# A change to a kernel

A Trainium2 kernel in raw Bass. Each change is traced through the code before it is run; then its result is given, and at the end why.

## The inputs

From the reference program:

~~~python
D_MODEL = 1024
BATCH = 1
SEQ = 256
DEPTH = 1
CHUNK = 64
N_META = 16
Q_BLOCK = 128
N_PAD = Q_BLOCK - N_META
PREFIX = N_PAD + N_META
MIX_WIDTH = D_MODEL
RET_HEADS = 4
RET_DV = (MIX_WIDTH // 2) // RET_HEADS
RET_DK = RET_DV // 2
FOX_HEADS = 8
FOX_DH = (MIX_WIDTH // 2) // FOX_HEADS
D_FF = 2816
CONV_W = 3
ROPE_BASE = 10000.0
EPS = 1e-6
NEG = -1e30
RET_QK = RET_HEADS * RET_DK
RET_V = RET_HEADS * RET_DV
FOX_W = FOX_HEADS * FOX_DH
SPLIT_POINTS = (RET_QK, 2 * RET_QK, 2 * RET_QK + RET_V, 2 * RET_QK + 2 * RET_V,
                2 * RET_QK + 2 * RET_V + FOX_W, 2 * RET_QK + 2 * RET_V + 2 * FOX_W,
                2 * RET_QK + 2 * RET_V + 3 * FOX_W)
IN_WIDTH = 2 * RET_QK + 2 * RET_V + 3 * FOX_W + FOX_HEADS
DEPTH_2 = 2
SB_HEADS = 8
SB_HEAD_DIM = 64
SB_WIDTH = SB_HEADS * SB_HEAD_DIM
CONV_CH = D_MODEL // 2
CONV_K = 31
NORM_EPS = 1e-6
LN_EPS = 1e-5
IN_SIZES = [SB_WIDTH, SB_WIDTH, SB_WIDTH, CONV_CH, CONV_CH, D_MODEL, D_MODEL]
def setup_inputs(seed=0):
    out = dict(first_inputs(seed))
    for name, value in second_inputs(seed + 1).items():
        if name != "x":
            out[name + "_2"] = value
    return out
def setup_inputs(seed=0):
    import zlib
    import numpy as np
    out = dict(_drawn_inputs(seed))
    spreads = {}
    factors = {'ret_norm_g': 5.411,
     'ffn_norm_g': 3.419,
     'conv_b': 5.02,
     'conv_b_2': 3.576,
     'conv_ln_b_2': 6.626}
    for name, (base, spread) in spreads.items():
        noise = np.random.default_rng([zlib.crc32(name.encode()), seed]).standard_normal(out[name].shape)
        drawn = base * np.exp(spread * noise) if base else spread * noise
        out[name] = __import__('jax').numpy.asarray(drawn.astype(out[name].dtype))
    for name, factor in factors.items():
        out[name] = (out[name] * factor).astype(out[name].dtype)
    return out
~~~

## The kernel

This version passes the check below. Parts that the changes do not touch are left out, as marked.

~~~python
from contextlib import ExitStack
import numpy as np
import concourse.bass as bass
from concourse import mybir
F32 = mybir.dt.float32
F32R = mybir.dt.float32r
ALU = mybir.AluOpType
ACT = mybir.ActivationFunctionType
P = 128
D = 1024
DC = D // P
SEQ, META = 256, 16
T = META + SEQ
# ... lines 14 to 17 left out
FOX_H, FOX_DH = 8, 64
SB_H, SB_DH = 8, 64
CONV_W, CONV_K = 3, 31
CC = 4
T_A, T_B = META - CONV_W + 1, META
PAD = 112
EPS, LN_EPS, NEG = 1e-6, 1e-5, -1e30
S8 = DC * P
HALF = FC // 2
S11 = HALF * P
BLK = [(0, 128), (128, 256), (256, 272)]
SB_AT = [0, 272, 416]
# ... lines 30 to 33 left out
RET_FROM = [0, 80, 208]
# ... lines 35 to 40 left out
N_UP, N_DN, N_WO, N_QKV1, N_MIX, N_AC = 11, 4, 2, 6, 9, 2
# ... lines 42 to 57 left out
for name, n in [("later", T), ("mask", FOXW), ("dist", RETW), ("cos", T), ("sin", T), ("prob", 2 * FOXW),
                ("probT", SBW), ("decay", 2 * RETW), ("csum", T), ("wff", DC * FOX_H), ("wffg", DC * FOX_H),
                ("fbias", 1), ("lf", 3 * FOX_H), ("mx", 8), ("nmx", 8), ("rsum", 8), ("rinv", 8)]:
# ... lines 61 to 81 left out
def tap_plan():
    plan, done, last, n = [], [0] * CC, [None] * CC, 0
    for s in range(4 * N_MIX):
        room = 0 if s < 2 else 4 if s < G_GLU else 6 if s % 2 == 0 or s <= SB_FROM else 4
        plan.append([])
        while room and min(done) < CONV_K:
            ready = [c for c in range(CC) if done[c] < CONV_K and s >= 2 * c + 2]
            c = min(ready, key=lambda c: (done[c], c))
            if not ready or (len(ready) == 1 and done[c] == CONV_K):
                break
            plan[-1].append((c, done[c], n, last[c]))
            last[c], done[c], n, room = n, done[c] + 1, n + 1, room - 1
    assert n == CC * CONV_K
    return plan
# ... lines 96 to 101 stand in the diff
def build(nc, hT, meta2, w8, w11, wff, fbias, prm_d, cst1_d, cst_d, outT):
    ctx = ExitStack()
    with ctx:
        def sb(name, shape, dt=F32):
            return ctx.enter_context(nc.sbuf_tensor(name, shape, dt))
        def sem(name):
            return ctx.enter_context(nc.semaphore(name))
        raw = sb("raw", [P, 4, S11])
        whi = sb("whi", [P, 4, S11], F32R)
        wlo = sb("wlo", [P, 4, S11], F32R)
        h = sb("h", [P, DC, T])
        xh = sb("xh", [P, DC, T], F32R)
        xl = sb("xl", [P, DC, T], F32R)
# ... lines 115 to 117 left out
        vT = sb("vT", [P, 3, 512])
# ... lines 119 to 121 left out
        m2 = sb("m2", [P, DC, META])
        acc = sb("acc", [P, T])
# ... lines 124 to 139 left out
        wff_s, wffg = (s1(x).rearrange("p (k n) -> p k n", k=DC) for x in ("wff", "wffg"))
        ff_s, fe_s, csum, fb_s = (s1(x)[0:FOX_H, :] for x in ("ff", "fe", "csum", "fbias"))
# ... lines 142 to 151 left out
        W = [ctx.enter_context(nc.psum_tensor(f"W{i}", [P, 512], F32)) for i in range(4)]
        X = [ctx.enter_context(nc.psum_tensor(f"X{i}", [P, 512], F32)) for i in range(4)]
        raw_landed = [sem(f"raw_landed{j}") for j in range(4)]
        hi_ready = [sem(f"hi_ready{j}") for j in range(4)]
        lo_ready = [sem(f"lo_ready{j}") for j in range(4)]
        mm_done = sem("mm_done")
        evac_done = sem("evac_done")
        xh_ready, xl_ready = sem("xh_ready"), sem("xl_ready")
        sq_ready, acc_done = sem("sq_ready"), sem("acc_done")
        acc_zero = sem("acc_zero")
        stat_mm, var_ready, sqrt_ready, r_ready = (sem(x) for x in ("stat_mm", "var_ready", "sqrt_ready", "r_ready"))
        conv_ready, act_ready = sem("conv_ready"), sem("act_ready")
# ... lines 164 to 170 stand in the diff
        wffg_ready, ff_mm, ff_step, ff_abs, ff_log, lt_mm, lf_ready, c_mm, c_ready = (
            sem(x) for x in ("wffg_ready", "ff_mm", "ff_step", "ff_abs", "ff_log", "lt_mm", "lf_ready", "c_mm", "c_ready"))
        vt_mm, vt_ready = sem("vt_mm"), sem("vt_ready")
        fl_mm, fl_max, fl_exp, fp_step, fp_ready, ft_mm, ft_ready, fo_mm, fo_hi, fo_lo, fl_step = (
            sem(x) for x in ("fl_mm", "fl_max", "fl_exp", "fp_step", "fp_ready", "ft_mm", "ft_ready", "fo_mm",
                             "fo_hi", "fo_lo", "fl_step"))
        rot_step, rot_ready = sem("rot_step"), sem("rot_ready")
        rs_mm, rd_ready, rs_ready, ro_mm, ro_copy, ro_sq, rv_mm, rvar_ready, rsqrt_ready, rn_step, rg_ready, ro_ready, ro_hi, ro_lo = (
            sem(x) for x in ("rs_mm", "rd_ready", "rs_ready", "ro_mm", "ro_copy", "ro_sq", "rv_mm", "rvar_ready",
                             "rsqrt_ready", "rn_step", "rg_ready", "ro_ready", "ro_hi", "ro_lo"))
        trans_done = sem("trans_done")
        glu_sig, u_ready, conv_step = (sem(x) for x in ("glu_sig", "u_ready", "conv_step"))
        v2_mm, v2_ready = sem("v2_mm"), sem("v2_ready")
        z_mm, soft_step, sp_step, keep_ready, cum_mm, arg_ready, attn_ready, o_mm, o_hi, o_lo = (
            sem(x) for x in ("z_mm", "soft_step", "sp_step", "keep_ready", "cum_mm", "arg_ready",
                             "attn_ready", "o_mm", "o_hi", "o_lo"))
        ln_step, ln_sum, ln_mm, ln_cent, ln_sq, ln_var, ln_sqrt, ln_rcp, ln_norm, ln_silu, s_hi, s_lo = (
            sem(x) for x in ("ln_step", "ln_sum", "ln_mm", "ln_cent", "ln_sq", "ln_var", "ln_sqrt", "ln_rcp", "ln_norm",
                             "ln_silu", "s_hi", "s_lo"))
        sig_ready, mix_ready, mix_hi, mix_lo = (
# ... lines 191 to 196 stand in the diff
        K8A, K8S, K11 = (S8, POOL_ALL), (S8, SHARED), (S11, SHARED)
        @block.sync
        def _(sp):
            def load(g, src, j, cols, first=False):
                if not first:
                    sp.wait_ge(hi_ready[j], g)
                    sp.wait_ge(lo_ready[j], g)
                sp.dma_start(raw[:, j, 0:cols], src).then_inc(raw_landed[j], 16)
            def slab8(n):
                return w8[bass.ds(n, 1), :, :].rearrange("a p c -> p (a c)")
            def slab11(n):
# ... lines 208 to 214 left out
            for i in range(DC // 2):
# ... lines 216 to 225 left out
            loads(N_WO, G_WO1, slab8, W8_WO1, S8)
            loads(N_UP, G_UP1, slab8, W8_UP1, S8)
            loads(N_DN, G_DN1, slab11, 0, S11)
            with sp.Fori(0, LAYERS) as l:
# ... lines 230 to 232 left out
                loads(N_MIX, g + L_MIX, slab8, n8 + W8_MIX, S8)
                loads(N_AC, g + L_AC, slab8, n8 + W8_AC, S8)
                loads(N_WO, g + L_WO, slab8, n8 + W8_WO, S8)
# ... lines 236 to 239 left out
            sp.wait_ge(out_ready, DC)
# ... lines 241 to 243 left out
        def _(pool):
            def lo(g, j, cols):
                pool.wait_ge(hi_ready[j], g + 1)
                pool.tensor_tensor(wlo[:, j, 0:cols], raw[:, j, 0:cols], whi[:, j, 0:cols].bitcast(F32),
                                   ALU.subtract).then_inc(lo_ready[j], 1)
# ... lines 249 to 256 left out
            los(N_WO, G_WO1, K8A)
            los(N_UP, G_UP1, K8S)
            los(N_DN, G_DN1, K11)
            with pool.Fori(0, LAYERS) as l:
# ... lines 261 to 263 left out
                los(N_MIX, g + L_MIX, K8A)
                los(N_AC, g + L_AC, K8A)
                los(N_WO, g + L_WO, K8S)
# ... lines 267 to 269 left out
        def _(act):
            def hi(g, j, cols, first=False):
                act.wait_ge(raw_landed[j], 16 * g + 16)
                if not first:
                    act.wait_ge(mm_done, 4 * g + j - 3)
                act.activation(whi[:, j, 0:cols], raw[:, j, 0:cols], ACT.Copy).then_inc(hi_ready[j], 1)
            def hi_ahead(g, j, own, nxt):
                dg, slot, cols, _ = ahead(j, own, nxt)
                hi(g + dg, slot, cols, first=isinstance(g, int) and g + dg == 0)
# ... lines 279 to 283 left out
            def split_x(p, m, t=0):
                act.activation(xh[:, bass.ds(m, 1), t:], h[:, bass.ds(m, 1), t:], ACT.Copy,
                               scale=prm[:, bass.ds(PRM_G + 8 * p + m, 1)]).then_inc(xh_ready, 1)
# ... lines 287 to 296 left out
                                act.wait_ge(conv_ready, c + 1)
                            else:
                                act.wait_ge(evac_done, 4 * (g + i) + j + 1)
                            act.activation(actv[:, b, t:], gate[:, b, 2 + t:T + 2], ACT.Silu).then_inc(act_ready, 1)
                        else:
                            act.wait_ge(prod_ready, FC * f + c + 1)
                            act.activation(ah[:, bass.ds(c, 1), t:], prod[:, b, t:], ACT.Copy).then_inc(ah_ready, 1)
                warm_up(ACT.Silu)
                with act.Fori(0, N_UP - 1) as i:
                    group(i, own, own)
                group(N_UP - 1, own, nxt)
# ... lines 308 to 315 stand in the diff
                        hi_ahead(g + i, j, K11, nxt)
                        if j % 2:
                            residual_tail(p, 2 * i + j // 2, j // 2, 4 * (g + i) + j + 1, t)
                act.preload_act_table_set("sqrt_and_others")
                with act.Fori(0, N_DN - 1) as i:
                    group(i, K11)
                group(N_DN - 1, nxt)
            def out_proj(g, p, own=K8S, t=0, rounded=0):
                act.preload_act_table_set("sqrt_and_others")
                for i in range(N_WO):
                    for j in range(4):
                        if 4 * i + j >= rounded:
                            hi_ahead(g + i, j, own, own if i < N_WO - 1 else K8S)
                        residual_tail(p, 4 * i + j, j % 2, 4 * (g + i) + j + 1, t)
            hi(0, 0, S8, first=True)
            act.wait_ge(prm_landed, 16)
            for m in range(DC):
                act.wait_ge(h_landed[m // 2], 16)
                split_x(0, m)
            for m in range(DC):
# ... lines 336 to 374 left out
            for s in range(4 * N_QKV1):
                if 0 <= s - FOX_FROM - 3 < FOX_H:
# ... lines 377 to 386 left out
                if 0 <= s - FOX_FROM - 1 < FOX_H:
# ... lines 388 to 401 left out
            for hd in range(1, RET_H):
                ret_sqrt(hd)
            act.wait_ge(evac_done, 4 * N_QKV1)
            act.activation(proj[:, RG:RG + 4, :], proj[:, RG:RG + 4, :], ACT.Silu).then_inc(rg_ready, 1)
            for hd in range(RET_H):
                act.wait_ge(ro_ready, hd + 1)
                act.activation(ah[:, hd, :], proj[:, RET_O + hd, :], ACT.Copy).then_inc(ro_hi, 1)
            out_proj(G_WO1, 1, K8A, T_A, rounded=1)
            sqrt_stat(1, T_A)
            ffn_up(G_UP1, 0, K8S, K11, conv=True)
            ffn_down(G_DN1, 2, K8S, T_B)
# ... lines 413 to 420 stand in the diff
                    n = 3 * (SB_H * l + hd)
                    act.wait_ge(z_mm, SB_H * l + hd + 1)
                    if hd:
                        act.wait_ge(keep_ready, SB_H * l + hd)
                    act.activation(soft, X[hd % 2][:, 0:SBW], ACT.Abs).then_inc(soft_step, 1)
                    act.wait_ge(soft_step, n + 1)
                    act.activation(soft, soft, ACT.Exp, scale=-1.0).then_inc(soft_step, 1)
                    act.wait_ge(soft_step, n + 2)
                    act.activation(soft, soft, ACT.Ln, bias=1.0).then_inc(soft_step, 1)
                def weights(hd):
                    act.wait_ge(arg_ready, SB_H * l + hd + 1)
# ... lines 432 to 435 left out
                for s in range(4 * N_MIX):
# ... lines 437 to 447 left out
                    if s == LN_FROM + 6:
                        act.wait_ge(ln_var, l + 1)
                        act.activation(acc[:, :], acc[:, :], ACT.Sqrt).then_inc(ln_sqrt, 1)
# ... lines 451 to 466 left out
                ga = g + N_MIX
                hi_ahead(ga, 0, K8A, K8A)
                act.wait_ge(evac_done, 4 * ga - DC)
                act.activation(proj[:, GSB:GSB + DC, :], proj[:, GSB:GSB + DC, :], ACT.Sigmoid).then_inc(sig_ready, 1)
                hi_ahead(ga, 1, K8A, K8A)
                act.wait_ge(evac_done, 4 * ga)
                act.activation(proj[:, GCV:GCV + DC, :], proj[:, GCV:GCV + DC, :], ACT.Sigmoid).then_inc(sig_ready, 1)
                hi_ahead(ga, 2, K8A, K8A)
                hi_ahead(ga, 3, K8A, K8A)
                for j in range(4):
                    hi_ahead(ga + 1, j, K8A, K8S)
                    for m in (2 * j, 2 * j + 1):
                        act.wait_ge(mix_ready, DC * l + m + 1)
                        act.activation(ah[:, DC + m, :], proj[:, GSB + m, :], ACT.Copy).then_inc(mix_hi, 1)
                out_proj(ga + N_AC, p)
# ... lines 482 to 493 left out
        def _(dve):
            def lo_ahead(g, j, own, nxt):
                dg, slot, cols, pools = ahead(j, own, nxt)
                if slot not in pools:
                    dve.wait_ge(hi_ready[slot], g + dg + 1)
                    dve.tensor_tensor(wlo[:, slot, 0:cols], raw[:, slot, 0:cols], whi[:, slot, 0:cols].bitcast(F32),
                                      ALU.subtract).then_inc(lo_ready[slot], 1)
            def norm_factor(p, t=0):
                dve.wait_ge(stat_mm, p + 1)
                dve.tensor_scalar(rinv[:, t:], X[3][:, t:T], 1.0 / D, EPS, ALU.mult, ALU.add).then_inc(var_ready, 1)
                dve.wait_ge(sqrt_ready, p + 1)
                dve.reciprocal(rinv[:, t:], rinv[:, t:]).then_inc(r_ready, 1)
            def scaled(out, bank, n, t=0):
# ... lines 507 to 513 stand in the diff
            def add_square(p, m, b, t=0, first=False):
                dve.wait_ge(sq_ready, 8 * p + m + 1)
                dve.wait_ge(acc_zero, p + 1)
                if not first:
                    dve.wait_ge(acc_done, 8 * p + m)
                dve.tensor_tensor(acc[:, t:], acc[:, t:], sq[:, b, t:], ALU.add).then_inc(acc_done, 1)
            def residual(p, m, b, bank, n, slabs, coef, t):
                dve.wait_ge(mm_done, n)
# ... lines 522 to 529 stand in the diff
                ta, tb = (T_A, T_B) if conv else (0, 0)
                def group(i, own, nxt):
                    for j in range(4):
                        b, c = j // 2, 2 * i + j // 2
                        n = 4 * (g + i) + j + 1
                        if j == 0:
                            dve.wait_ge(r_ready, p + 1)
                        if j % 2 == 0:
                            scaled(gate[:, b, 2 + ta:T + 2], j, n, ta).then_inc(evac_done, 1)
                        if j % 2 == 0 and conv:
                            dve.wait_ge(evac_done, n)
                            w = [prm[:, bass.ds(PRM_CW1 + CONV_W * c + k, 1)] for k in range(CONV_W)]
                            dve.tensor_scalar(actv[:, b, tb:], gate[:, b, tb:T], w[0], prm[:, bass.ds(PRM_CB1 + c, 1)],
                                              ALU.mult, ALU.add).then_inc(cv_step, 1)
                            dve.wait_ge(cv_step, 2 * c + 1)
                            dve.scalar_tensor_tensor(actv[:, b, tb:], gate[:, b, tb + 1:T + 1], w[1], actv[:, b, tb:],
                                                     ALU.mult, ALU.add).then_inc(cv_step, 1)
                            dve.wait_ge(cv_step, 2 * c + 2)
                            dve.scalar_tensor_tensor(gate[:, b, tb + 2:T + 2], gate[:, b, tb + 2:T + 2], w[2],
                                                     actv[:, b, tb:], ALU.mult, ALU.add).then_inc(conv_ready, 1)
                        if j % 2:
                            scaled(upv[:, tb:], j, n, tb).then_inc(evac_done, 1)
                            dve.wait_ge(evac_done, n)
                            dve.wait_ge(act_ready, FC * f + c + 1)
                            dve.tensor_tensor(prod[:, b, tb:], actv[:, b, tb:], upv[:, tb:], ALU.mult).then_inc(prod_ready, 1)
                        lo_ahead(g + i, j, own, nxt)
                        if j >= 2:
                            cc = 2 * i + j - 2
                            dve.wait_ge(ah_ready, FC * f + cc + 1)
                            dve.tensor_tensor(al[:, bass.ds(cc, 1), tb:], prod[:, j - 2, tb:],
                                              ah[:, bass.ds(cc, 1), tb:].bitcast(F32), ALU.subtract).then_inc(al_ready, 1)
# ... lines 561 to 566 left out
                        lo_ahead(g + i, j, K11, nxt)
                        if j % 2:
                            residual(p, 2 * i + j // 2, j // 2, j - 1, 4 * (g + i) + j + 1, 2, coef, t)
                clear_sum()
                with dve.Fori(0, N_DN - 1) as i:
                    group(i, K11)
                group(N_DN - 1, nxt)
            def out_proj(g, p, own=K8S, t=0):
                clear_sum()
                for i in range(N_WO):
                    for j in range(4):
# ... lines 578 to 583 stand in the diff
            dve.wait_ge(hi_ready[0], 1)
            dve.tensor_tensor(wlo[:, 0, 0:S8], raw[:, 0, 0:S8], whi[:, 0, 0:S8].bitcast(F32),
                              ALU.subtract).then_inc(lo_ready[0], 1)
            dve.wait_ge(prm_landed, 16)
            for m in range(DC):
                dve.wait_ge(h_landed[m // 2], 16)
                take_lo(0, m)
            dve.wait_ge(ff_landed, 32)
            for k in range(DC):
                dve.tensor_scalar(wffg[:, k, :], wff_s[:, k, :], prm[:, PRM_G + k:PRM_G + k + 1], None,
                                  ALU.mult).then_inc(wffg_ready, 1)
            for m in range(DC):
                add_square(0, m, m % 2, first=m == 0)
            def rows(b):
                return BLK[b][1] - BLK[b][0]
            def forget_gates():
                dve.wait_ge(ff_mm, 1)
                dve.tensor_tensor(ff_s, X[2][0:FOX_H, 0:T], rinv[0:FOX_H, :], ALU.mult).then_inc(ff_step, 1)
# ... lines 602 to 608 left out
            def forget_tokens():
                dve.wait_ge(lt_mm, 1)
                for b in range(3):
                    dve.tensor_scalar(lf_s[0:rows(b), FOX_H * b:FOX_H * b + FOX_H], X[2][0:rows(b), FOX_H * b:FOX_H * b + FOX_H],
                                      -1.0 / FOX_DH ** -0.5, None, ALU.mult).then_inc(lf_ready, 1)
            def fox_max(hd):
                dve.wait_ge(fl_mm, hd + 1)
                if hd == 0:
                    dve.wait_ge(zero_set, 2)
# ... lines 618 to 638 left out
            def values_on_tokens(k, b, bank):
                dve.wait_ge(vt_mm, k + 1)
                dve.tensor_copy(vT[0:rows(b), b, :], X[bank][0:rows(b), :]).then_inc(vt_ready, 1)
# ... lines 642 to 671 left out
            for s in range(4 * N_QKV1):
# ... lines 673 to 677 left out
                if s == FOX_FROM:
                    dve.wait_ge(c_mm, 1)
                    dve.tensor_copy(csum, X[2][0:FOX_H, 0:T]).then_inc(c_ready, 1)
                if 0 <= s - FOX_FROM - 2 < FOX_H:
                    fox_probs(s - FOX_FROM - 2)
                if 0 <= s - FOX_FROM - 1 < FOX_H:
# ... lines 684 to 707 left out
                if s == RET_T:
                    dve.wait_ge(fo_mm, FOX_H)
# ... lines 710 to 727 left out
            out_proj(G_WO1, 1, K8A, T_A)
            norm_factor(1, T_A)
            ffn_up(G_UP1, 0, 1, K8S, K11, conv=True)
            ffn_down(G_DN1, 2, K8S, 1.0, T_B)
            dve.wait_ge(m2_landed, 16)
            dve.tensor_copy(h[:, :, 0:META], m2[:, :, :]).then_inc(trans_done, 1)
            norm_factor(2, T_B)
            clear_sum()
            dve.wait_ge(r_ready, 3)
            for m in range(DC + 1):
                if m < DC:
                    dve.scalar_tensor_tensor(h[:, m, META:], h[:, m, META:], prm[:, PRM_G + 16 + m:PRM_G + 17 + m],
                                             rinv[:, META:], ALU.mult, ALU.mult).then_inc(trans_done, 1)
# ... lines 741 to 747 stand in the diff
            def mixer(g, l, p):
                def taps(s):
                    for c, k, own, before in TAPS[s]:
                        w = prm[:, bass.ds(PRM_CW2 + CC * CONV_K * l + CONV_K * c + k, 1)]
                        if k == 0:
                            dve.wait_ge(u_ready, CC * l + c + 1)
                            dve.tensor_scalar(y[:, c, :], u[:, c, 0:T], w, prm[:, bass.ds(PRM_CB2 + CC * l + c, 1)],
                                              ALU.mult, ALU.add).then_inc(conv_step, 1)
                        else:
                            dve.wait_ge(conv_step, CC * CONV_K * l + before + 1)
                            dve.scalar_tensor_tensor(y[:, c, :], u[:, c, k:k + T], w, y[:, c, :], ALU.mult,
# ... lines 759 to 776 left out
                ga = g + N_MIX
                for s in range(4 * N_MIX):
# ... lines 779 to 784 left out
                    if s == LN_FROM:
                        dve.wait_ge(conv_step, CC * CONV_K * (l + 1))
                        dve.tensor_tensor(acc[:, :], y[:, 0, :], y[:, 1, :], ALU.add).then_inc(ln_step, 1)
                        dve.tensor_tensor(sq[:, 0, :], y[:, 2, :], y[:, 3, :], ALU.add).then_inc(ln_step, 1)
                        dve.wait_ge(ln_step, 5 * l + 2)
                        dve.tensor_tensor(acc[:, :], acc[:, :], sq[:, 0, :], ALU.add).then_inc(ln_sum, 1)
# ... lines 791 to 796 left out
                    if s == LN_FROM + 4:
                        dve.wait_ge(ln_sq, CC * (l + 1))
                        dve.tensor_tensor(acc[:, :], u[:, 0, CONV_K - 1:], u[:, 1, CONV_K - 1:], ALU.add).then_inc(ln_step, 1)
                        dve.tensor_tensor(sq[:, 0, :], u[:, 2, CONV_K - 1:], u[:, 3, CONV_K - 1:], ALU.add).then_inc(ln_step, 1)
                        dve.wait_ge(ln_step, 5 * l + 5)
                        dve.tensor_tensor(acc[:, :], acc[:, :], sq[:, 0, :], ALU.add).then_inc(ln_sum, 1)
                    if s == LN_FROM + 6:
                        dve.wait_ge(ln_mm, 2 * l + 2)
                        dve.tensor_scalar(acc[:, :], X[3][:, 0:T], 1.0 / (CC * P), LN_EPS, ALU.mult, ALU.add).then_inc(ln_var, 1)
                    if s == LN_FROM + 7:
                        dve.wait_ge(ln_sqrt, l + 1)
                        dve.reciprocal(sq[:, 0, :], acc[:, :]).then_inc(ln_rcp, 1)
# ... lines 809 to 820 left out
                    elif s < G_QK and s % 2 == 0:
                        dve.wait_ge(mm_done, n)
                        dve.scalar_tensor_tensor(proj[:, QQ + (s - G_V) // 2, :], W[j][:, 0:T], SB_DH ** -0.5, rinv[:, :],
# ... lines 824 to 828 left out
                    if G_V + 1 < s <= G_V + 4:
                        b = s - G_V - 2
                        dve.wait_ge(v2_mm, 3 * l + b + 1)
                        dve.tensor_copy(vT[0:rows(b), b, :], X[1 + b][0:rows(b), :]).then_inc(v2_ready, 1)
# ... lines 833 to 835 left out
                def attn_gate(j):
                    for m in (2 * j, 2 * j + 1):
                        dve.wait_ge(mm_done, 4 * ga + j + 1)
                        dve.wait_ge(sig_ready, 2 * l + 1)
                        ins = dve.tensor_tensor(proj[:, GSB + m, :], W[m % 4][:, 0:T], proj[:, GSB + m, :], ALU.mult)
                    ins.then_inc(evac_done, 1)
# ... lines 842 to 846 left out
                gb = ga + 1
                for j in range(4):
                    lo_ahead(gb, j, K8A, K8S)
                    for m in (2 * j, 2 * j + 1):
                        dve.wait_ge(mm_done, 4 * gb + j + 1)
                        dve.wait_ge(sig_ready, 2 * l + 2)
                        ins = dve.tensor_tensor(proj[:, GCV + m, :], W[m % 4][:, 0:T], proj[:, GCV + m, :], ALU.mult)
                    ins.then_inc(evac_done, 1)
# ... lines 855 to 858 left out
                    for m in (2 * j, 2 * j + 1):
                        dve.wait_ge(mix_hi, DC * l + m + 1)
                        dve.tensor_tensor(al[:, DC + m, :], proj[:, GSB + m, :], ah[:, DC + m, :].bitcast(F32),
                                          ALU.subtract).then_inc(mix_lo, 1)
                out_proj(ga + N_AC, p)
# ... lines 864 to 876 left out
            for m in range(DC):
# ... lines 878 to 880 left out
        def _(pe):
            def emptied(n):
                if not (isinstance(n, int) and n <= 0):
                    pe.wait_ge(evac_done, n)
            def slab(g, j, rhs, out, at=0, start=True, stop=True, each=None):
                pe.wait_ge(lo_ready[j], g + 1)
                for k, (mh, ml) in enumerate(rhs):
                    if each is not None and k >= each[2]:
                        pe.wait_ge(each[0], each[1] + k - each[2] + 1)
                    w = slice((at + k) * P, (at + k + 1) * P)
                    pe.matmul(out, whi[:, j, w], mh, start=start and k == 0, stop=False, skip_group_check=True)
                    pe.matmul(out, whi[:, j, w], ml, start=False, stop=False, skip_group_check=True)
                    ins = pe.matmul(out, wlo[:, j, w], mh, start=False, stop=stop and k == len(rhs) - 1,
                                    skip_group_check=True)
                return ins
            def x_rhs(t=0):
                return [(xh[:, k, t:], xl[:, k, t:]) for k in range(DC)]
            def a_rhs(t=0):
                return [(ah[:, k, t:], al[:, k, t:]) for k in range(FC)]
            X_RHS, A_RHS = x_rhs(), a_rhs()
            def stat(p, t=0):
                pe.wait_ge(acc_done, 8 * p + 8)
                pe.matmul(X[3][:, t:T], ones, acc[:, t:], start=True, stop=True, skip_group_check=True).then_inc(stat_mm, 1)
# ... lines 904 to 915 stand in the diff
                        project(g + i, j, x_rhs(t), t=t)
            def ffn_down(g, f, t=0):
                def group(i, first=False):
                    for j in range(4):
                        half = j % 2
                        if half == 0:
                            emptied(4 * (g + i) + j - 3)
                        slab(g + i, j, a_rhs(t)[half * HALF:(half + 1) * HALF], W[j - half][:, t:T], start=half == 0,
                             stop=half == 1, each=(al_ready, FC * f + half * HALF, 0) if first and j < 2 else None).then_inc(mm_done, 1)
                group(0, first=True)
# ... lines 926 to 935 stand in the diff
                a, e = BLK[b]
                if b < 2:
                    return pe.transpose(out[:, P * c:P * c + P], src[:, a:e], ident)
                return mm(out[0:16, P * c:P * c + P], src[:, a:e], ident, c == 0)
            def forget_logits():
                pe.wait_ge(wffg_ready, DC)
                for k in range(DC):
                    pe.wait_ge(h_landed[k // 2], 16)
                    ins = mm(X[2][0:FOX_H, 0:T], wffg[:, k, :], h[:, k, :], k == 0)
                ins.then_inc(ff_mm, 1)
            def forget_turn():
                pe.wait_ge(ff_step, 3)
                for b, (a, e) in enumerate(BLK):
                    ins = mm(X[2][0:e - a, FOX_H * b:FOX_H * b + FOX_H], ff_s[:, a:e], ident[0:FOX_H, 0:FOX_H], b == 0)
                ins.then_inc(lt_mm, 1)
            def forget_sums():
                pe.wait_ge(lf_ready, 3)
                pe.wait_ge(c1_landed, 16)
                for b, (a, e) in enumerate(BLK):
                    ins = mm(X[2][0:FOX_H, a:T], lf_s[0:e - a, FOX_H * b:FOX_H * b + FOX_H], later[0:e - a, 0:T - a], b == 0)
                ins.then_inc(c_mm, 1)
            def fox_logits(hd):
                c, p0 = hd // 2, 64 * (hd % 2)
                if hd == 0:
                    pe.wait_ge(vt_ready, 3)
                    pe.wait_ge(c_ready, 1)
                else:
                    pe.wait_ge(fl_max, hd)
                pe.wait_ge(evac_done, FK + 2 * c + 1)
                q, k = proj[p0:p0 + 64, FQ + 2 * c, :], proj[p0:p0 + 64, FK + 2 * c, :]
                def bias(out, b, m):
                    return mm(out, ident[0:FOX_H, hd:hd + 1].to_broadcast([FOX_H, m]), csum[:, 0:BLK[b][1]], False)
                mm(X[0][:, 0:128], q[:, 0:128], k[:, 0:128], True)
                mm(X[0][:, 128:384], q[:, 128:256], k[:, 0:256], False)
                bias(X[0][:, 0:128], 0, P)
                bias(X[0][:, 128:384], 1, P)
                mm(X[1][0:16, 0:T], q[:, 256:T], k[:, 0:T], True)
                bias(X[1][0:16, 0:T], 2, 16).then_inc(fl_mm, 1)
            def fox_turn(hd):
# ... lines 975 to 983 left out
                mm(X[2][0:16, 416:432], pb[0:16, 640:656], ident[0:16, 0:16], True).then_inc(ft_mm, 1)
            def fox_values(hd):
# ... lines 986 to 989 left out
                for b in range(3):
                    r = BLK[b][1] - BLK[b][0]
                    ins = mm(X[3][p0:p0 + 64, BLK[b][0]:T], vT[0:r, b, 64 * hd:64 * hd + 64],
                             probT[0:r, SB_AT[b]:SB_AT[b] + T - BLK[b][0]], b == 0)
                ins.then_inc(fo_mm, 1)
            def ret_scores(hd):
                pe.wait_ge(rot_ready, 4)
                if hd == 0:
                    pe.wait_ge(fl_max, FOX_H)
# ... lines 999 to 1003 left out
                for b in range(3):
# ... lines 1005 to 1007 left out
                    for half in range(2):
                        ins = mm(X[min(b, 1)][0:e - a, at:at + w], proj[p0:p0 + 32, ROTK + half, a:e],
                                 proj[p0:p0 + 32, ROTQ + half, RET_FROM[b]:T], b < 2 and half == 0)
                ins.then_inc(rs_mm, 1)
            def ret_values(hd):
                pe.wait_ge(rs_ready, 3 * hd + 3)
                if hd == 0:
                    pe.wait_ge(vt_ready, 6)
                else:
                    pe.wait_ge(ro_sq, hd)
                for b in range(3):
                    r = BLK[b][1] - BLK[b][0]
                    ins = mm(X[2][:, RET_FROM[b]:T], vT[0:r, b, P * hd:P * hd + P],
                             decay[0:r, hd % 2, RET_AT[b]:RET_AT[b] + T - RET_FROM[b]], b == 0)
                ins.then_inc(ro_mm, 1)
            def ret_sums(hd):
                pe.wait_ge(ro_sq, hd + 1)
# ... lines 1025 to 1030 stand in the diff
                    pe.wait_ge(cst_landed, 16)
                    stat(0)
                    forget_logits()
                if s == 4:
                    forget_turn()
                if s == 5:
                    pe.wait_ge(evac_done, FV + CC)
                    for b, bank in enumerate((0, 1, 3)):
                        for c in range(CC):
                            ins = turn(X[bank], c, proj[:, FV + c, :], b)
                        ins.then_inc(vt_mm, 1)
# ... lines 1042 to 1053 stand in the diff
                    pe.wait_ge(fo_lo, CC)
                    pe.wait_ge(rs_ready, 6)
                    for b, bank in enumerate((2, 3, 0)):
                        for c in range(CC):
                            ins = turn(X[bank], c, proj[:, RV + c, :], b)
                        ins.then_inc(vt_mm, 1)
                if RET_S <= s < RET_S + 2:
                    ret_scores(s - RET_S)
                if s >= RET_V:
                    ret_values(s - RET_V)
                if RET_V <= s < RET_V + 2:
# ... lines 1065 to 1070 left out
            fox, ret = a_rhs(T_A)[CC:DC], a_rhs(T_A)[0:CC]
            for j in range(4):
                emptied(4 * G_WO1 + j - 3)
                slab(G_WO1, j, fox, W[j][:, T_A:T], stop=False)
            for j in range(4):
                slab(G_WO1, j, ret, W[j][:, T_A:T], at=CC, start=False,
                     each=(ro_lo, 0, 0) if j == 0 else None).then_inc(mm_done, 1)
            for j in range(4):
                project(G_WO1 + 1, j, fox + ret, t=T_A)
            ffn_up(G_UP1, 1, T_A, T_B)
            ffn_down(G_DN1, 0, T_B)
            stat(2, T_B)
            def mixer(g, l):
                def scores(hd):
# ... lines 1085 to 1090 left out
                    for b in range(3):
                        a, w = P * b, T - P * b
                        ins = mm(X[bank][:, SB_AT[b]:SB_AT[b] + w], kpad[p0:p0 + 64, c, a:a + P],
                                 proj[p0:p0 + 64, QQ + c, a:T], b == 0)
                    ins.then_inc(z_mm, 1)
                def sums(hd):
                    bank = hd % 2
                    pe.wait_ge(keep_ready, SB_H * l + hd + 1)
                    for b in range(3):
                        for jb in range(b, 3):
                            r = BLK[jb][1] - BLK[jb][0]
                            w = T - P * jb
                            ins = mm(X[bank][:, SB_AT[b] + P * (jb - b):SB_AT[b] + P * (jb - b) + w],
                                     (trige if jb == b else ones)[0:r, :], keep[0:r, SB_AT[jb]:SB_AT[jb] + w], False)
                    ins.then_inc(cum_mm, 1)
                def values(hd):
# ... lines 1107 to 1111 left out
                        pe.wait_ge(o_lo, CC * l + c)
                    for b in range(3):
                        r = BLK[b][1] - BLK[b][0]
                        ins = mm(X[2][p0:p0 + 64, P * b:T], vT[0:r, b, 64 * hd:64 * hd + 64],
                                 attn[0:r, SB_AT[b]:SB_AT[b] + T - P * b], b == 0)
                    ins.then_inc(o_mm, 1)
                def channel_sums(k):
                    pe.wait_ge(ln_sum, 2 * l + k)
                    mm(X[3][:, 0:T], ones, acc[:, :], True).then_inc(ln_mm, 1)
                def branch(ga, j, rhs):
                    emptied(4 * ga + j - 1)
# ... lines 1123 to 1132 stand in the diff
                            for c in range(CC):
                                ins = turn(X[1 + b], c, proj[:, VV + c, :], b)
                            ins.then_inc(v2_mm, 1)
                    hd, late = divmod(s - SB_FROM, 2)
                    if not late and 2 <= hd < SB_H + 2:
                        values(hd - 2)
                    if not late and 1 <= hd < SB_H + 1:
                        sums(hd - 1)
                    if not late and 0 <= hd < SB_H:
                        scores(hd)
                    if s == LN_FROM + 1:
                        channel_sums(1)
                    if s == LN_FROM + 5:
                        channel_sums(2)
                ga = g + N_MIX
                pe.wait_ge(o_lo, CC * l + CC)
                for j in range(4):
                    branch(ga, j, A_RHS[0:CC])
# ... lines 1151 to 1157 stand in the diff
                ffn_down(g + L_DNA, 1 + 2 * l)
                mixer(g + L_MIX, l)
                ffn_up(g + L_UPB, p + 1)
                ffn_down(g + L_DNB, 2 + 2 * l)
            stat(3 + 3 * LAYERS)
def tiles(w, cols):
    k = w.shape[0] // P
    return w[:, cols].reshape(k, P, P).transpose(1, 0, 2).reshape(P, k * P)
def chunk_cols(start, n):
    return [np.arange(start + P * c, start + P * c + P) for c in range(n)]
def interleaved(a, b):
# ... lines 1169 to 1172 left out
def down_slabs(w):
    return [tiles(w[half * HALF * P:(half + 1) * HALF * P], c) for c in chunk_cols(0, DC) for half in range(2)]
def branch_slabs(w):
    cols = chunk_cols(0, DC)
# ... lines 1177 to 1204 left out
def kernel(**inputs):
# ... lines 1206 to 1213 left out
    s8 += [tiles(w_out, c) for c in chunk_cols(0, DC)]
    s8 += [tiles(a["w_up"][0], c) for c in interleaved(chunk_cols(0, FC), chunk_cols(FF, FC))]
    s11 = down_slabs(a["w_down"][0])
    for l in range(LAYERS):
        for f in ("ffn1", "ffn2"):
            up = [tiles(w, c) for c in chunk_cols(0, FC) for w in (a[f + "_w_gate_2"][l], a[f + "_w_up_2"][l])]
            if f == "ffn2":
# ... lines 1221 to 1225 left out
                s8 += [tiles(a["w_out_2"][l], c) for c in chunk_cols(0, DC)]
# ... lines 1227 to 1239 left out
    arrays = {
        "hT": np.concatenate([a["meta_tokens"], a["x"][0]], 0).T.reshape(DC, P, T).transpose(1, 0, 2),
        "meta2": a["meta_2"].T.reshape(DC, P, META).transpose(1, 0, 2),
        "w8": np.stack(s8),
        "w11": np.stack(s11),
        "wff": w_in[:, at[7]:].reshape(DC, P, 8).transpose(1, 0, 2),
        "fbias": a["fox_forget_b"].reshape(FOX_H, 1),
# ... lines 1247 to 1254 left out
    out = nc.dram_tensor("out_0", (P, DC, SEQ), F32, kind="ExternalOutput").ap()
# ... lines 1256 to 1259 left out
~~~

## The check

Each version is built for the chip and then run in the instruction-level simulator with its race detector on. The run must end, and the outputs must be finite and agree with the reference within bounds. A version can fail by a data race, a semaphore race, a deadlock, NaN or inf, wrong values, a read of memory that it has not written, or a refusal by the build. The simulator fills memory that was never written with NaN and refuses most reads of bytes that still belong to an earlier tile.

## Change 1, to the kernel above

~~~diff
--- before.py
+++ after.py
@@ -96,6 +96,7 @@
 TAPS = tap_plan()
 FOX_FROM = 7
 RET_S, RET_T, RET_V = 18, 20, 21
+WARM_UP = 6
 FV, FQ, FK, RQ, RK, RV, RG = 0, 4, 5, 12, 14, 16, 20
 ROTQ, ROTK, RET_O, RET_VAR = 0, 2, 12, 4
 VV, QQ, GSB, GCV = 0, 4, 8, 16
@@ -164,7 +165,7 @@
         up_ready, prod_ready = sem("up_ready"), sem("prod_ready")
         ah_ready, al_ready = sem("ah_ready"), sem("al_ready")
         cv_step = sem("cv_step")
-        zero_set = sem("zero_set")
+        zero_set, warm_set = sem("zero_set"), sem("warm_set")
         h_landed = [sem(f"h_landed{i}") for i in range(DC // 2)]
         prm_landed, cst_landed, c1_landed, m2_landed, ff_landed = (
             sem(x) for x in ("prm_landed", "cst_landed", "c1_landed", "m2_landed", "ff_landed"))
@@ -191,6 +192,8 @@
             sem(x) for x in ("sig_ready", "mix_ready", "mix_hi", "mix_lo"))
         out_ready, out_sent = sem("out_ready"), sem("out_sent")
         block = ctx.enter_context(nc.Block())
+        def split_base(p):
+            return 8 * p if isinstance(p, int) and p <= 2 else 8 * p - 8
         POOL_ALL, SHARED = (0, 1, 2, 3), (0, 2)
         def ahead(j, own, nxt):
             return (0, 3, *own) if j == 0 else (1, j - 1, *nxt)
@@ -308,8 +311,9 @@
             def residual_tail(p, m, b, n, t):
                 act.wait_ge(acc_done, 8 * p + m - 1)
                 act.wait_ge(evac_done, n)
-                split_x(p, m, t)
                 square(p, m, b, t)
+                if not (isinstance(p, int) and p == 2):
+                    split_x(p, m, t)
             def ffn_down(g, p, nxt, t=0):
                 def group(i, nxt):
                     for j in range(4):
@@ -413,8 +417,9 @@
             sqrt_stat(2, T_B)
             for m in range(DC):
                 act.wait_ge(trans_done, m + 2)
+                split_x(3, m)
+            for m in range(DC):
                 act.wait_ge(acc_done, 8 * 3 + m - 1)
-                split_x(3, m)
                 square(3, m, m % 2)
             def mixer(g, l, p):
                 def soften(hd):
@@ -507,7 +512,7 @@
                 dve.wait_ge(mm_done, n)
                 return dve.tensor_tensor(out, W[bank][:, t:T], rinv[:, t:], ALU.mult)
             def take_lo(p, m, t=0):
-                dve.wait_ge(xh_ready, 8 * p + m + 1)
+                dve.wait_ge(xh_ready, split_base(p) + m + 1)
                 dve.scalar_tensor_tensor(xl[:, bass.ds(m, 1), t:], h[:, bass.ds(m, 1), t:],
                                          prm[:, bass.ds(PRM_G + 8 * p + m, 1)],
                                          xh[:, bass.ds(m, 1), t:].bitcast(F32), ALU.mult, ALU.subtract).then_inc(xl_ready, 1)
@@ -522,8 +527,9 @@
                 dve.scalar_tensor_tensor(h[:, bass.ds(m, 1), t:], W[bank][:, t:T], coef, h[:, bass.ds(m, 1), t:],
                                          ALU.mult, ALU.add).then_inc(evac_done, slabs)
                 dve.wait_ge(evac_done, n)
-                take_lo(p, m, t)
                 add_square(p, m, b, t)
+                if not (isinstance(p, int) and p == 2):
+                    take_lo(p, m, t)
             def clear_sum():
                 dve.memset(acc[:, :], 0.0).then_inc(acc_zero, 1)
             def ffn_up(g, f, p, own, nxt, conv=False):
@@ -578,6 +584,7 @@
                         lo_ahead(g + i, j, own, own if i < N_WO - 1 else K8S)
                         residual(p, 4 * i + j, j % 2, j, 4 * (g + i) + j + 1, 1, 1.0, t)
             dve.memset(warm[:, :], 0.0)
+            dve.memset(vT[:, 0, :], 0.0).then_inc(warm_set, 1)
             clear_sum()
             dve.memset(s1("mx"), 0.0).then_inc(zero_set, 1)
             dve.memset(s1("rsum"), 1.0).then_inc(zero_set, 1)
@@ -741,7 +748,8 @@
                 if m:
                     dve.wait_ge(trans_done, m + 1)
                     take_lo(3, m - 1)
-                    add_square(3, m - 1, (m - 1) % 2)
+            for m in range(DC):
+                add_square(3, m, m % 2)
             dve.memset(kpad[:, :, T:], 0.0).then_inc(zero_set, 1)
             dve.memset(u[:, :, 0:CONV_K - 1], 0.0).then_inc(zero_set, 1)
             dve.wait_ge(zero_set, 4)
@@ -904,12 +912,27 @@
             def project(g, j, rhs, each=None, behind=3, t=0):
                 emptied(4 * g + j - behind)
                 slab(g, j, rhs, W[j][:, t:T], each=each).then_inc(mm_done, 1)
+            def first_pair(g, rhss, each, behind=(3, 3), t=(0, 0)):
+                for j in range(2):
+                    emptied(4 * g + j - behind[j])
+                    pe.wait_ge(lo_ready[j], g + 1)
+                for k in range(DC):
+                    pe.wait_ge(each[0], each[1] + k + 1)
+                    w = slice(k * P, k * P + P)
+                    for j in range(2):
+                        mh, ml = rhss[j][k]
+                        out = W[j][:, t[j]:T]
+                        pe.matmul(out, whi[:, j, w], mh, start=k == 0, stop=False, skip_group_check=True)
+                        pe.matmul(out, whi[:, j, w], ml, start=False, stop=False, skip_group_check=True)
+                        ins = pe.matmul(out, wlo[:, j, w], mh, start=False, stop=k == DC - 1, skip_group_check=True)
+                        if k == DC - 1:
+                            ins.then_inc(mm_done, 1)
             def ffn_up(g, p, ta=0, tb=0):
-                for j in range(4):
+                first_pair(g, (x_rhs(ta), x_rhs(tb)), (xl_ready, split_base(p)), t=(ta, tb))
+                stat(p, ta)
+                for j in range(2, 4):
                     t = tb if j % 2 else ta
-                    project(g, j, x_rhs(t), each=(xl_ready, 8 * p, 0) if j == 0 else None, t=t)
-                    if j == 0:
-                        stat(p, ta)
+                    project(g, j, x_rhs(t), t=t)
                 with pe.Fori(1, N_UP) as i:
                     for j in range(4):
                         t = tb if j % 2 else ta
@@ -926,10 +949,9 @@
                 with pe.Fori(1, N_DN) as i:
                     group(i)
             def out_proj(g, rhs, ready, behind=(3, 3, 3, 3)):
-                for i in range(N_WO):
-                    for j in range(4):
-                        project(g + i, j, rhs, each=ready if i == 0 and j == 0 else None,
-                                behind=3 if i else behind[j])
+                first_pair(g, (rhs, rhs), ready, behind)
+                for n in range(2, 4 * N_WO):
+                    project(g + n // 4, n % 4, rhs, behind=behind[n] if n < 4 else 3)
             def mm(out, lhsT, rhs, start):
                 return pe.matmul(out, lhsT, rhs, start=start, stop=True, skip_group_check=True)
             def turn(out, c, src, b):
@@ -1025,6 +1047,9 @@
                 if hd:
                     pe.wait_ge(rvar_ready, hd)
                 mm(X[3][:, 0:T], ones, sq[:, hd % 2, :], True).then_inc(rv_mm, 1)
+            pe.wait_ge(warm_set, 1)
+            for _ in range(WARM_UP):
+                mm(X[0][:, 0:T], vT[:, 0, 0:P], vT[:, 0, 0:T], True)
             for s in range(4 * N_QKV1):
                 project(s // 4, s % 4, X_RHS, each=(xl_ready, 0, 0) if s == 0 else None)
                 if s == 2:
@@ -1042,12 +1067,12 @@
                 if s == FOX_FROM - 1:
                     forget_sums()
                 hd = s - FOX_FROM
+                if 0 <= hd < FOX_H:
+                    fox_logits(hd)
                 if 0 <= hd - 3 < FOX_H:
                     fox_values(hd - 3)
                 if 0 <= hd - 2 < FOX_H:
                     fox_turn(hd - 2)
-                if 0 <= hd < FOX_H:
-                    fox_logits(hd)
                 if s == RET_T:
                     pe.wait_ge(evac_done, RV + CC)
                     pe.wait_ge(ft_ready, 2 * FOX_H)
@@ -1123,10 +1148,10 @@
                     for half in range(2):
                         ins = slab(ga, j, rhs, W[(2 * j + half) % 4][:, 0:T], at=CC * half)
                     ins.then_inc(mm_done, 1)
-                for s in range(4 * N_MIX):
-                    project(g + s // 4, s % 4, X_RHS, each=(xl_ready, 8 * (4 + 3 * l), 0) if s == 0 else None)
-                    if s == 0:
-                        stat(4 + 3 * l)
+                first_pair(g, (X_RHS, X_RHS), (xl_ready, split_base(4 + 3 * l)))
+                stat(4 + 3 * l)
+                for s in range(2, 4 * N_MIX):
+                    project(g + s // 4, s % 4, X_RHS)
                     if s == G_V + 1:
                         pe.wait_ge(evac_done, 4 * g + G_V)
                         for b in range(3):
@@ -1151,7 +1176,7 @@
                 pe.wait_ge(s_lo, CC * l + CC)
                 for j in range(4):
                     branch(ga + 1, j, A_RHS[CC:2 * CC])
-                out_proj(ga + N_AC, A_RHS[DC:2 * DC], (mix_lo, DC * l, 0), behind=(1, 2, 2, 3))
+                out_proj(ga + N_AC, A_RHS[DC:2 * DC], (mix_lo, DC * l), behind=(1, 2, 2, 3))
             with pe.Fori(0, LAYERS) as l:
                 g, p = G_LAYER + PER_LAYER * l, 4 + 3 * l
                 ffn_up(g + L_UPA, p - 1)
~~~

### Trace

1. Hunks in order.
   - `WARM_UP = 6` is a constant; `warm_set` is one new semaphore.
   - `split_base(p)` is the new base for `xh_ready`/`xl_ready`.
   - ACT `residual_tail`: square before split, and no split for pass 2.
   - ACT pass 3: all splits first, then all squares.
   - DVE `take_lo` uses `split_base`; `residual` does `add_square` first and skips `take_lo` for pass 2.
   - DVE memset of `vT[:, 0, :]`; in DVE pass 3 the squares get their own loop.
   - PE `first_pair` interleaves W[0] and W[1]; `ffn_up`, `out_proj` and the mixer use it, and `stat` moves behind slab 1.
   - Six warm-up matmuls into X[0]; `fox_logits(hd)` moves ahead of `fox_values(hd-3)` and `fox_turn(hd-2)`.
   - The mixer's `out_proj` passes a two-element `ready`.

2. Split counts. Passes run 0, 1, 2, 3, then 4+3l and on. Pass 2 no longer increments `xh_ready` or `xl_ready`. Pass 0 covers 1..8, pass 1 covers 9..16, pass 3 covers 17..24, pass 4 covers 25..32. `split_base(0)=0`, `(1)=8`, `(3)=16`, and for the expression 4+3l it gives 24+24l. At l=0 the mixer waits for 25..32, and `ffn_up(g + L_UPA, p - 1)` has p-1=3+3l, base 16, waiting for 17..24. At l=1, p-1=6 gives 40: passes 0, 1, 3, 4, 5 come before it, five times eight. The counts agree. The skip test needs a Python int equal to 2, which only `ffn_down(G_DN1, 2, ...)` supplies, on both engines.

3. Does anything read pass 2's xh or xl? After it PE issues only `stat(2, T_B)`, which reads `acc`; the next reader is pass 3's `ffn_up`, after new splits. Could `split_x(3, m)` overwrite xh while the first FFN's up matmuls still read it? ACT waits `trans_done` m+2, which DVE raises after the pass 2 residuals, whose `mm_done` waits cover every earlier matmul. The Trainium skill's TensorE page states that MATMULs complete in program order, so that closes it.

4. Residual order. DVE: evacuate, `add_square(m)` waiting `sq_ready` 8p+m+1, then `take_lo(m)`. ACT: wait `acc_done` 8p+m-1, wait `evac_done` n, square, split. For m=0 of pass 1, ACT needs `acc_done` 7, already past; for m=2 it needs 9, given by DVE's `add_square(1,0)`. At m=7 it needs 14, from `add_square(1,5)`. No opposite wait arises. From m=2 on within a pass, the sq slot m%2 was last read by the add for m-2, which the ACT wait covers.

5. Pass 3. DVE m=0 raises `trans_done` to 2; m=1 raises it to 3, waits for 2, and `take_lo(3,0)` waits `xh_ready` 17. ACT's first split waits `trans_done` 2 and gives 17. The last trip, m=8, waits 9 and `xh_ready` 24; ACT's m=7 split waits 9. Then ACT square 0 waits `acc_done` 23 and square 1 waits 24, both reached by pass 2; square 2 waits 25. DVE `add_square(3,0)` waits `sq_ready` 25, `acc_zero` 4 and `acc_done` 24. The clears printed are the initial one, `out_proj`, `ffn_down` and the one before this loop: four. It moves. `first` is not set, but 24 is exactly the count after pass 2.

6. Warm-up operands. `vT` is [P, 3, 512] F32; the memset writes 512 columns of block 0 on all partitions, and the matmuls read 0:128 and 0:272 of it. PE waits `warm_set` 1, so the reads follow the write. The output is 272 fp32 of X[0], one bank, start=True. Does DVE later overwrite vT during these reads? `values_on_tokens` waits `vt_mm`, raised by later PE work. X[0] is next written by PE's own `turn` at s == 5. No bits leak, since it accumulates nowhere and `fox_logits` begins with start=True.

7. `first_pair` banks and flags. For each k it issues three matmuls to W[0], then three to W[1]. Does start=True on W[1] clear W[0]'s bits? The skill's PSUM page limits the clear to the bank of the output; W[0] and W[1] are full 512-column fp32 tensors, hence separate banks. `mm_done` is raised for j=0 at its last matmul, then for j=1, keeping values 4g+1 and 4g+2 in order. DVE may read W[0] while PE finishes W[1], a different bank. `hi` for slot 0 of g+1 waits 4g+1, after slot 0's last use.

8. Can the early wait on `lo_ready[1]` at g+1 deadlock? By `ahead`, slot 1 of group g is split at j=2 of the group before. ACT's `hi` waits `mm_done` 4g-2, the preceding group's slab 1. In `ffn_up` after `out_proj`, ACT's copy and DVE's `lo_ahead` occur at the last group's j=2, ahead of residuals that need only finished slabs. It closes. `emptied` for j=1 asks 4g-2, given by the previous phase's residuals.

9. The mixer's `out_proj`, behind (1,2,...): both members wait `evac_done` 4g-1. The last branch trips use W[0], W[1] at j=2 and W[2], W[3] at j=3; 4g-1 covers j=2's evacuation. n=2 asks 4g+2-2=4g and n=3 asks 4g, so W[2] and W[3] are free. DVE makes lo slot 1 at j=2, following ACT's `hi` at j=2; ACT gets there after mixes 0..3, which DVE has supplied in j=0 and 1. PE has already issued all branches. `mix_lo` DC*l+1..+8 follows. No cycle.

10. `stat` after two slabs: it waits `acc_done` 8p+8, which no PE result of this group gates. DVE's first `scaled` needs `r_ready`, hence `stat_mm`, which PE issues before slab 2. Slab 2 asks only 4g-1 evacuations, slab 3 asks 4g, both previous-phase. In the mixer, s = 0 and 1 skip the side work; PE's side work starts at `s == G_V + 1`, so nothing is lost there.

11. Fox order. `fox_logits(hd)` overwrites X[0] and X[1] after `fl_max` hd, the same guard as before; the turns use X[2] and the values X[3]. Did the removed earlier waits protect the banks? `fox_turn(hd-2)` speaks for head hd-2 only, while the last reader is head hd-1, so `fl_max` has to be what covers it. Deadlock: could DVE or ACT need the values of hd-3 before the maximum of hd-1? DVE does `fox_probs(hd-2)`, then a block for hd-1; those need PE work of step s-1 and ACT's earlier exponential. ACT's block for hd-3 precedes its block for hd-1, but `fox_logits(hd)` needs only the maximum of hd-1. Lines 684 to 707 and 377 to 401 are left out; the printed ones show no cycle.

12. Weighing. The split counts, the pass 3 loops, bank use and slab readiness all close with numbers. The riskiest new access is the interleaved accumulation into W[0] and W[1], closed by the separate banks and the two `emptied` waits; the remaining doubt is the hidden fox consumers. The forecast is a pass.

Verdict before the run: it passes the check (chance of passing: 85 in 100).

### Result

The version passed the check.

## Why change 1 passed

A near version failed with a data race:

~~~text
RaceCondition: Single-core race (core 0)
WRITE(acc) without proper synchronization with prior op READ(acc) which is PE instruction #6, but this WRITE is only synchronized with PE instructions through #0.
Prior Instruction I-5944 :  PE Matmult out=[dt.float32@X0_set:[[512, 128], [1, 272]]] in=[dt.float32@acc_set:[[272, 128], [1, 272]], dt.float32@acc_set:[[272, 128], [1, 128]]] start_tensor_calc=True stop_tensor_calc=True tile_size=(128, 128) tile_position=(0, 0) 
[cut]
~~~

From that version to this one:

~~~diff
--- before.py
+++ after.py
@@ -166,5 +166,5 @@
         ah_ready, al_ready = sem("ah_ready"), sem("al_ready")
         cv_step = sem("cv_step")
-        zero_set = sem("zero_set")
+        zero_set, warm_set = sem("zero_set"), sem("warm_set")
         h_landed = [sem(f"h_landed{i}") for i in range(DC // 2)]
         prm_landed, cst_landed, c1_landed, m2_landed, ff_landed = (
@@ -585,4 +585,5 @@
                         residual(p, 4 * i + j, j % 2, j, 4 * (g + i) + j + 1, 1, 1.0, t)
             dve.memset(warm[:, :], 0.0)
+            dve.memset(vT[:, 0, :], 0.0).then_inc(warm_set, 1)
             clear_sum()
             dve.memset(s1("mx"), 0.0).then_inc(zero_set, 1)
@@ -1047,7 +1048,7 @@
                     pe.wait_ge(rvar_ready, hd)
                 mm(X[3][:, 0:T], ones, sq[:, hd % 2, :], True).then_inc(rv_mm, 1)
-            pe.wait_ge(acc_zero, 1)
+            pe.wait_ge(warm_set, 1)
             for _ in range(WARM_UP):
-                mm(X[0][:, 0:T], acc[:, 0:P], acc[:, :], True)
+                mm(X[0][:, 0:T], vT[:, 0, 0:P], vT[:, 0, 0:T], True)
             for s in range(4 * N_QKV1):
                 project(s // 4, s % 4, X_RHS, each=(xl_ready, 0, 0) if s == 0 else None)
~~~

The easiest place to break is the six warm-up matmuls, which read a zeroed buffer, write a result into X[0] that nothing uses, and raise no semaphore. Whoever overwrites that buffer later needs another signal that PE has finished.

In the near version the buffer was `acc`, read as `acc[:, 0:P]` and `acc[:, :]`. The message prints exactly that: a PE matmul into X0, 272 columns, with `acc` operands of 128 and 272 columns. The later write to `acc` is likely `add_square(0, 0, first=True)` (the writer is not printed). That waits `sq_ready` and `acc_zero`, and `first` skips `acc_done`; none of these comes from PE. "WRITE(acc) ... only synchronized with PE instructions through #0" fits.

In this version the matmuls read `vT[:, 0, 0:P]` and `vT[:, 0, 0:T]`, after `pe.wait_ge(warm_set, 1)`, which follows the memset of those bytes. The next printed writer of `vT` is `values_on_tokens`, behind `dve.wait_ge(vt_mm, k + 1)`. PE raises `vt_mm` at s == 5, after the warm-up in program order, and the Trainium skill's TensorE page says matmuls complete in that order.

The deciding rule, that a write must be ordered after prior reads by another engine, comes from the message. The count changes hold too: skipping pass 2's splits is matched by `8 * p - 8`.

The trace in hindsight. The forecast was right. Step 6 decided it: it asked who overwrites `vT` while the warm-up reads it, and closed that with `vt_mm`. Step 12 ranked the interleaved accumulation into W[0] and W[1] as riskiest, whereas the near version's run broke on the warm-up's buffer. 

Step 9 rested on left-out lines for the production of `mix_ready`. Step 10's placing of the side work rested on the unprinted values of `G_V`, `SB_FROM` and `LN_FROM`. Step 11 rested on the left-out fox blocks of ACT and DVE. The simulator pass settles these doubts for the checker: no race or deadlock was reported there. No chip run is shown.

To carry over. When dummy warm-up matmuls that signal nothing are added, find the next writer of the buffer they read, and check that it waits, directly or through another engine, on a semaphore which a later PE matmul or transpose raises.
